# Interleaving the adaLN modulation weight loads with the input-projection blocks: load order, PSUM banks and staging buffers of the trunk

A Trainium2 kernel in raw Bass, reviewed for correctness before it was run.

## The reference

~~~python
import jax, jax.numpy as jnp
from jax import lax
import numpy as np
D_MODEL = 1024
BATCH = 1
SEQ = 256
DEPTH = 1
DEC_BATCH = 8
DEC_SEQ = 1
PAST_LEN = 2048
PAGE_SIZE = 128
POOL_WIDTH = 1024
POOL_WINDOWS = (2, 4, 8, 16)
POOL_GROUPS = len(POOL_WINDOWS)
POOL_GROUP_WIDTH = POOL_WIDTH // POOL_GROUPS
POOL_BUF = max(POOL_WINDOWS) - 1
RET_HEADS = 4
RET_QK_DIM = D_MODEL // RET_HEADS
RET_V_DIM = 2 * D_MODEL // RET_HEADS
RET_QK_WIDTH = RET_HEADS * RET_QK_DIM
RET_V_WIDTH = RET_HEADS * RET_V_DIM
RET_CHUNK = 128
ROPE_BASE = 10000.0
IN_SIZES = (POOL_WIDTH, RET_QK_WIDTH, RET_QK_WIDTH, RET_V_WIDTH, RET_V_WIDTH, D_MODEL, D_MODEL)
IN_WIDTH = sum(IN_SIZES)
IN_SPLITS = tuple(int(s) for s in np.cumsum(IN_SIZES)[:-1])
N_EXPERTS = 32
TOP_K = 4
D_EXPERT = D_MODEL
SWIGLU_LIMIT = 7.0
SWIGLU_ALPHA = 1.702
N_MOD = 6
EPS = 1e-6
kernel_name = "pool_retention_moe_adaln_decode_step"
def rmsnorm(x, g=None):
    xf = x.astype(jnp.float32)
    y = xf * lax.rsqrt(jnp.mean(xf * xf, axis=-1, keepdims=True) + EPS)
    if g is not None:
        y = y * g.astype(jnp.float32)
    return y.astype(x.dtype)
def retention_log_decay():
    return jnp.log(1.0 - jnp.power(2.0, -5.0 - jnp.arange(RET_HEADS, dtype=jnp.float32)))
def rotary(x, pos):
    half = x.shape[-1] // 2
    inv = jnp.power(ROPE_BASE, -jnp.arange(half, dtype=jnp.float32) / half)
    ang = pos.astype(jnp.float32)[:, None] * inv[None, :]
    cos, sin = jnp.cos(ang), jnp.sin(ang)
    x1, x2 = x[..., :half], x[..., half:]
    return jnp.concatenate([x1 * cos - x2 * sin, x2 * cos + x1 * sin], axis=-1)
def pool_mixer(u, buf, pos0, w_pool, pool_scale):
    T = u.shape[1]
    L = POOL_BUF
    ext = jnp.concatenate([buf.astype(jnp.float32), u.astype(jnp.float32)], axis=1)
    cs = jnp.concatenate([jnp.zeros_like(ext[:, :1]), jnp.cumsum(ext, axis=1)], axis=1)
    end = cs[:, L + 1:L + 1 + T]
    pos = pos0 + jnp.arange(T, dtype=jnp.int32)
    outs = []
    for gi, w in enumerate(POOL_WINDOWS):
        sl = slice(gi * POOL_GROUP_WIDTH, (gi + 1) * POOL_GROUP_WIDTH)
        start = cs[:, L + 1 - w:L + 1 - w + T, sl]
        cnt = jnp.minimum(w, pos + 1).astype(jnp.float32)[None, :, None]
        pooled = (end[..., sl] - start) / cnt - ext[:, L:, sl]
        outs.append(jnp.einsum('btc,cd->btd', pooled, w_pool[gi].astype(jnp.float32)))
    y = jnp.concatenate(outs, axis=-1) * pool_scale.astype(jnp.float32)
    new_buf = ext[:, -L:]
    return y.astype(u.dtype), new_buf
def retention_block(q, k, v, S, log_gamma):
    C = q.shape[2]
    i = jnp.arange(C, dtype=jnp.float32)
    diff = i[:, None] - i[None, :]
    lg = log_gamma[:, None, None]
    decay = jnp.where(diff[None] >= 0, jnp.exp(lg * jnp.maximum(diff, 0.0)[None]), 0.0)
    scores = jnp.einsum('bhid,bhjd->bhij', q, k) * decay[None]
    q_dec = q * jnp.exp(log_gamma[:, None] * (i + 1.0)[None])[None, :, :, None]
    o = jnp.einsum('bhij,bhjv->bhiv', scores, v) + jnp.einsum('bhid,bhdv->bhiv', q_dec, S)
    k_dec = k * jnp.exp(log_gamma[:, None] * (C - 1.0 - i)[None])[None, :, :, None]
    S_new = jnp.exp(log_gamma * C)[None, :, None, None] * S + jnp.einsum('bhjd,bhjv->bhdv', k_dec, v)
    return o, S_new
def retention(q, k, v, S0, log_gamma):
    B, H, T, _ = q.shape
    C = RET_CHUNK if T % RET_CHUNK == 0 else T
    NC = T // C
    def to_chunks(a):
        return jnp.moveaxis(a.reshape(B, H, NC, C, a.shape[-1]), 2, 0)
    def step(S, qkv):
        qc, kc, vc = qkv
        o, S = retention_block(qc, kc, vc, S, log_gamma)
        return S, o
    S, o = lax.scan(step, S0, (to_chunks(q), to_chunks(k), to_chunks(v)))
    o = jnp.moveaxis(o, 0, 2).reshape(B, H, T, -1)
    return o, S
def token_mixer(h, pool_buf, ret_state, pos0, w_in, w_pool, pool_scale, w_up_pool, w_up_ret, w_out):
    B, T, _ = h.shape
    proj = h @ w_in
    u, q, k, v, g_ret, g_a, g_b = jnp.split(proj, IN_SPLITS, axis=-1)
    y_a, new_buf = pool_mixer(u, pool_buf, pos0, w_pool, pool_scale)
    pos = pos0 + jnp.arange(T, dtype=jnp.int32)
    def heads(a, d):
        return jnp.transpose(a.astype(jnp.float32).reshape(B, T, RET_HEADS, d), (0, 2, 1, 3))
    qh = rotary(heads(q, RET_QK_DIM), pos)
    kh = rotary(heads(k, RET_QK_DIM), pos) * (RET_QK_DIM ** -0.5)
    vh = heads(v, RET_V_DIM)
    o, S_new = retention(qh, kh, vh, ret_state.astype(jnp.float32), retention_log_decay())
    o = rmsnorm(o)
    o = jnp.transpose(o, (0, 2, 1, 3)).reshape(B, T, RET_V_WIDTH)
    y_b = (jax.nn.silu(g_ret.astype(jnp.float32)) * o).astype(h.dtype)
    merged = jax.nn.sigmoid(g_a) * (y_a @ w_up_pool) + jax.nn.sigmoid(g_b) * (y_b @ w_up_ret)
    return merged @ w_out, new_buf, S_new
def moe(h, w_router, b_router, w_expert_in, b_expert_in, w_expert_out, b_expert_out):
    B, T, D = h.shape
    xf = h.reshape(B * T, D)
    logits = (xf @ w_router + b_router).astype(jnp.float32)
    top_val, top_idx = lax.top_k(logits, TOP_K)
    top_w = jax.nn.softmax(top_val, axis=-1)
    comb = jnp.sum(jax.nn.one_hot(top_idx, N_EXPERTS, dtype=jnp.float32) * top_w[..., None], axis=1)
    y = jnp.zeros((B * T, D), jnp.float32)
    for e in range(N_EXPERTS):
        hh = (xf @ w_expert_in[e] + b_expert_in[e]).astype(jnp.float32)
        gate = jnp.minimum(hh[:, :D_EXPERT], SWIGLU_LIMIT)
        lin = jnp.clip(hh[:, D_EXPERT:], -SWIGLU_LIMIT, SWIGLU_LIMIT)
        act = ((lin + 1.0) * gate * jax.nn.sigmoid(SWIGLU_ALPHA * gate)).astype(h.dtype)
        y = y + comb[:, e:e + 1] * (act @ w_expert_out[e] + b_expert_out[e]).astype(jnp.float32)
    return y.astype(h.dtype).reshape(B, T, D)
def layer(x, c, pool_buf, ret_state, pos0, w_ada, b_ada, norm1_g, w_in, w_pool, pool_scale,
          w_up_pool, w_up_ret, w_out, norm2_g, w_router, b_router,
          w_expert_in, b_expert_in, w_expert_out, b_expert_out):
    mod = jax.nn.silu(c) @ w_ada + b_ada
    sh1, sc1, gt1, sh2, sc2, gt2 = jnp.split(mod[:, None, :], N_MOD, axis=-1)
    h = rmsnorm(x, norm1_g) * (1.0 + sc1) + sh1
    mix, new_buf, new_state = token_mixer(h, pool_buf, ret_state, pos0, w_in, w_pool, pool_scale,
                                          w_up_pool, w_up_ret, w_out)
    x = x + gt1 * mix
    h = rmsnorm(x, norm2_g) * (1.0 + sc2) + sh2
    x = x + gt2 * moe(h, w_router, b_router, w_expert_in, b_expert_in, w_expert_out, b_expert_out)
    return x, new_buf, new_state
def setup_inputs(seed: int = 0) -> dict:
    key = jax.random.key(seed)
    ks = jax.random.split(key, 24)
    f32 = jnp.float32
    D, E, F = D_MODEL, N_EXPERTS, D_EXPERT
    def nrm(k, shape, scale):
        return jax.random.normal(k, shape, f32) * scale
    return {
        "x_prompt": nrm(ks[0], (BATCH, SEQ, D), 1.0),
        "x_sample": nrm(ks[1], (DEC_BATCH, DEC_SEQ, D), 1.0),
        "c_prompt": nrm(ks[2], (BATCH, D), 1.0),
        "c_sample": nrm(ks[3], (DEC_BATCH, D), 1.0),
        "state_pool": nrm(ks[4], (DEPTH, DEC_BATCH, POOL_BUF, POOL_WIDTH), 1.0),
        "state_ret": nrm(ks[5], (DEPTH, DEC_BATCH, RET_HEADS, RET_QK_DIM, RET_V_DIM), 1.0),
        "w_ada": nrm(ks[6], (DEPTH, D, N_MOD * D), 0.5 * D ** -0.5),
        "b_ada": nrm(ks[7], (DEPTH, N_MOD * D), 0.02),
        "norm1_g": 1.0 + nrm(ks[8], (DEPTH, D), 0.1),
        "w_in": nrm(ks[9], (DEPTH, D, IN_WIDTH), D ** -0.5),
        "w_pool": nrm(ks[10], (DEPTH, POOL_GROUPS, POOL_GROUP_WIDTH, POOL_GROUP_WIDTH), POOL_GROUP_WIDTH ** -0.5),
        "pool_scale": 1.0 + nrm(ks[11], (DEPTH, POOL_WIDTH), 0.1),
        "w_up_pool": nrm(ks[12], (DEPTH, POOL_WIDTH, D), POOL_WIDTH ** -0.5),
        "w_up_ret": nrm(ks[13], (DEPTH, RET_V_WIDTH, D), RET_V_WIDTH ** -0.5),
        "w_out": nrm(ks[14], (DEPTH, D, D), D ** -0.5),
        "norm2_g": 1.0 + nrm(ks[15], (DEPTH, D), 0.1),
        "w_router": nrm(ks[16], (DEPTH, D, E), D ** -0.5),
        "b_router": nrm(ks[17], (DEPTH, E), 0.01),
        "w_expert_in": nrm(ks[18], (DEPTH, E, D, 2 * F), D ** -0.5),
        "b_expert_in": nrm(ks[19], (DEPTH, E, 2 * F), 0.01),
        "w_expert_out": nrm(ks[20], (DEPTH, E, F, D), F ** -0.5),
        "b_expert_out": nrm(ks[21], (DEPTH, E, D), 0.01),
        "final_norm_g": 1.0 + nrm(ks[22], (D,), 0.1),
    }
def reference(x_prompt, x_sample, c_prompt, c_sample, state_pool, state_ret,
              w_ada, b_ada, norm1_g, w_in, w_pool, pool_scale, w_up_pool, w_up_ret, w_out,
              norm2_g, w_router, b_router, w_expert_in, b_expert_in, w_expert_out, b_expert_out,
              final_norm_g):
    xp, xs = x_prompt, x_sample
    pool_p, ret_p, pool_s, ret_s = [], [], [], []
    for l in range(DEPTH):
        weights = (w_ada[l], b_ada[l], norm1_g[l], w_in[l], w_pool[l], pool_scale[l],
                   w_up_pool[l], w_up_ret[l], w_out[l], norm2_g[l], w_router[l], b_router[l],
                   w_expert_in[l], b_expert_in[l], w_expert_out[l], b_expert_out[l])
        buf0 = jnp.zeros((xp.shape[0], POOL_BUF, POOL_WIDTH), jnp.float32)
        S0 = jnp.zeros((xp.shape[0], RET_HEADS, RET_QK_DIM, RET_V_DIM), jnp.float32)
        xp, nb_p, ns_p = layer(xp, c_prompt, buf0, S0, 0, *weights)
        xs, nb_s, ns_s = layer(xs, c_sample, state_pool[l], state_ret[l], PAST_LEN, *weights)
        pool_p.append(nb_p.astype(x_prompt.dtype))
        ret_p.append(ns_p.astype(x_prompt.dtype))
        pool_s.append(nb_s.astype(state_pool.dtype))
        ret_s.append(ns_s.astype(state_ret.dtype))
    y_prompt = rmsnorm(xp, final_norm_g)
    y_sample = rmsnorm(xs, final_norm_g)
    new_pool_prompt = jnp.stack(pool_p, axis=0)
    new_ret_prompt = jnp.stack(ret_p, axis=0)
    new_pool_sample = jnp.stack(pool_s, axis=0)
    new_ret_sample = jnp.stack(ret_s, axis=0)
    return (y_prompt, y_sample, new_pool_prompt, new_ret_prompt, new_pool_sample, new_ret_sample)
_drawn_inputs = setup_inputs
def setup_inputs(seed=0):
    import zlib
    import numpy as np
    out = dict(_drawn_inputs(seed))
    spreads = {}
    factors = {'pool_scale': 2.763, 'b_router': 7.716, 'b_expert_in': 29.991, 'b_expert_out': 36.611}
    for name, (base, spread) in spreads.items():
        noise = np.random.default_rng([zlib.crc32(name.encode()), seed]).standard_normal(out[name].shape)
        drawn = base * np.exp(spread * noise) if base else spread * noise
        out[name] = __import__('jax').numpy.asarray(drawn.astype(out[name].dtype))
    for name, factor in factors.items():
        out[name] = (out[name] * factor).astype(out[name].dtype)
    return out
~~~

## The kernel before

This version passed the check below.

Parts that the change does not touch are left out, as marked.

~~~python
from contextlib import ExitStack
import numpy as np
import concourse.bass as bass
from concourse import mybir
F32 = mybir.dt.float32
F32R = mybir.dt.float32r
BF16 = mybir.dt.bfloat16
U32 = mybir.dt.uint32
I32 = mybir.dt.int32
ALU = mybir.AluOpType
ACT = mybir.ActivationFunctionType
AX = mybir.AxisListType.X
P = 128
D = 1024
KC = D // P
TP, TS = 256, 8
T = TP + TS
NB = 1 + TS
COL = 512
HEADS, QK, VD = 4, 256, 512
IN_W = 9 * D
NCH = IN_W // P
U0, Q0, K0, V0, G0, GA0, GB0 = 0, 8, 16, 24, 40, 56, 64
WINDOWS = (2, 4, 8, 16)
BUF = 15
E = 32
TOPK = 4
LIMIT, ALPHA, EPS = 7.0, 1.702, 1e-6
PAST = 2048
GROUP = 32
ADA_CHUNKS = 12
ADA_FIRST = 4
IN_BLOCKS = IN_W // COL
RING = 3
PAD = 16
EXT = PAD + TP
POOL_GW = D // len(WINDOWS)
SMALL_LOADS = 9
SKIP = 4096.0
GAMMA = [float(np.exp(np.log(np.float32(1) - np.float32(2) ** np.float32(-5 - h)))) for h in range(HEADS)]
TILES = [(0, P), (P, P), (TP, TS)]
CONST = {}
_at = 0
for _name, _w in [("ident", P), ("iota", P), ("selc", T), ("tokv", 4), ("eye96", 36),
                  ("ones", P), ("upper", P), ("cos", T), ("sin", T), ("decay", HEADS * TP), ("kdecay", 2 * HEADS),
                  ("sel", TS * P), ("eye8", TS * TS), ("cntinv", 4 * TP)]:
    CONST[_name] = (_at, _w)
    _at += _w
CONST_W = _at
def constant_table():
# ... lines 51 to 67 left out
    put("eye8", np.tile(np.eye(TS).reshape(1, -1), (P, 1)))
    put("iota", np.tile(np.arange(P), (P, 1)))
    put("cntinv", np.tile(np.stack([1.0 / np.minimum(w, np.arange(TP) + 1) for w in WINDOWS]).reshape(1, -1), (P, 1)))
    put("selc", np.concatenate([np.eye(NB)[:, :1].repeat(TP, 1), np.eye(NB)[:, 1:]], 1))
    put("tokv", np.arange(P)[:, None] + P * np.arange(4)[None, :])
    put("eye96", np.tile(np.eye(E), (3, 1)))
    return t
def trunk_kernel(nc, x_prompt, x_sample, c_prompt, c_sample, state_pool, state_ret, w_ada, b_ada, norm1_g, w_in,
# ... lines 76 to 78 left out
    h2_rows = nc.dram_tensor("h2_rows", (T, D), F32, kind="Internal").ap()
    x1_rows = nc.dram_tensor("x1_rows", (T, D), F32, kind="Internal").ap()
    expert_rows = nc.dram_tensor("expert_rows", (T * TOPK, D), F32, kind="Internal").ap()
    ctx = ExitStack()
    with ctx:
        top = [(nc.sbuf_base + 63) // 64 * 64]
        def at(name, shape, offset, dt=F32):
            return nc.alloc_sbuf_tensor_at(name, shape, dt, offset=offset)
        def size(shape, dt=F32):
            return (int(np.prod(shape[1:])) * (2 if dt == BF16 else 4) + 31) // 32 * 32
        def new(name, shape, dt=F32):
            t = at(name, shape, top[0], dt)
            top[0] += size(shape, dt)
            return t
        dead_at = top[0] + 4 * CONST["ones"][0]
        ct = new("ct", [P, CONST_W])
        xT = new("xT", [P, KC, T])
        vecT = new("vecT", [P, 72])
        modT = new("modT", [P, 48, NB])
        scale1 = new("scale1", [P, KC, NB])
        scale2 = new("scale2", [P, KC, NB])
        rstd = new("rstd", [P, T])
        sq = new("sq", [P, 2, T])
        u_tail = new("u_tail", [P, KC, BUF + TS])
        outer_sum = new("outer_sum", [P, KC, TS])
        dead_end = top[0]
        ring = [new(f"ring{s}", [P, KC, COL]) for s in range(RING)]
        work = top[0]
        projT = new("projT", [P, NCH, T])
        h_at = top[0]
        hT = new("hT", [P, KC, T])
        v_at = top[0]
        vtok = new("vtok", [P, 3, HEADS * VD])
        misc = top[0]
        top[0] += 2 * 4096
        scoresT = new("scoresT", [P, 2, TP + P])
        s_stage = new("s_stage", [P, 2, VD])
        q_mask = new("q_mask", [P, 2 * HEADS, TS, TS])
        assert top[0] <= nc.sbuf_usable_end, (top[0], nc.sbuf_usable_end)
        xtok = at("xtok", [P, 3, D], v_at)
        rows72 = at("rows72", [72, P], v_at + 12288)
        crow = at("crow", [NB, D], v_at + 12800)
        csil = at("csil", [NB, D], v_at + 16896)
        cT = at("cT", [P, KC, GROUP], v_at + 20992)
        ext = at("ext", [P, KC, EXT], v_at)
        sum2 = at("sum2", [P, KC, EXT], v_at + size([P, KC, EXT]))
        sum4 = at("sum4", [P, 6, EXT], v_at + 2 * size([P, KC, EXT]))
        o_rows = at("o_rows", [TS, HEADS * VD], v_at)
        o_sq = at("o_sq", [P, 4, T], v_at + 8192)
        up_a = at("up_a", [P, T], v_at + 12544)
        up_b = at("up_b", [P, T], v_at + 13696)
        mod_stage = at("mod_stage", [P, 3, COL], work)
        spool = at("spool", [TS * BUF, D], h_at)
        rot_a = at("rot_a", [P, HEADS, T], h_at)
        rot_b = at("rot_b", [P, HEADS, T], h_at + size([P, HEADS, T]))
        kdec = at("kdec", [P, 2, D], h_at)
        extS = at("extS", [P, KC, TS, 16], misc)
        u_rows = at("u_rows", [BUF + TS, D], misc + 4096)
        outer = at("outer", [P, 2, 2, VD], misc)
        mergedT = projT[:, K0:K0 + KC, :]
        top[0] = work
        moe_ring = list(ring) + [new(f"moe_ring{s}", [P, KC, COL]) for s in range(3, 6)]
        moe_ring_at = [dead_end + s * size([P, KC, COL]) for s in range(6)]
        moe5_at = top[0] - size([P, KC, COL])
        xg_at = top[0]
        xg = new("xg", [P, D])
        xgT_at = top[0]
        xgT_hi = new("xgT_hi", [P, 2, KC, P], F32R)
        xgT_lo = new("xgT_lo", [P, 2, KC, P], F32R)
        w_hi = [at(f"w_hi{i}", [P, KC // 2, COL], dead_at + i * size([P, KC // 2, COL]), F32R) for i in range(3)]
        assert dead_at + 3 * size([P, KC // 2, COL]) <= dead_end
        w_hi.append(new("w_hi3", [P, KC // 2, COL], F32R))
        w_lo = [at(f"w_lo{s}", [P, KC, COL], moe_ring_at[s], F32R) for s in range(4)]
        actT = new("actT", [P, KC, P])
        act_at = top[0]
        act = new("act", [P, 2, COL])
        glu_g = new("glu_g", [P, COL])
        glu_l = new("glu_l", [P, COL])
        glu_s = new("glu_s", [P, COL])
        ostage_at = top[0]
        ostage = new("ostage", [P, 2, D])
        bsplit = new("bsplit", [96, 2 * D], BF16)
# ... lines 161 to 196 left out
        ps = ctx.enter_context(nc.psum_tensor("ps", [P, 8, 512], F32))
# ... lines 198 to 202 left out
        def over(ap, n):
            return ap.unsqueeze(1).broadcast_to([ap.shape[0], n, ap.shape[1]])
        def each(ap, n):
            return ap.unsqueeze(2).broadcast_to([ap.shape[0], ap.shape[1], n])
        def sem(name):
            return ctx.enter_context(nc.semaphore(name))
# ... lines 209 to 242 left out
        h2_copied = [sem("h2_copied0"), sem("h2_copied1")]
        route_in, bias_in, logit_ready, mask_sum = sem("route_in"), sem("bias_in"), sem("logit_ready"), sem("mask_sum")
        routes_ready, exp_in, exp_out, ranked = sem("routes_ready"), sem("exp_in"), sem("exp_out"), sem("ranked")
        prep_ready, comb_turned, bias_split = sem("prep_ready"), sem("comb_turned"), sem("bias_split")
        moe_loaded = [sem(f"moe_loaded{s}") for s in range(6)]
        picked_ready, slots_ready, slots_taken = sem("picked_ready"), sem("slots_ready"), sem("slots_taken")
        slots_settled = sem("slots_settled")
        bias_sel_ready, xg_loaded, xg_turned, xg_taken = sem("bias_sel_ready"), sem("xg_loaded"), sem("xg_turned"), sem("xg_taken")
        hidden_ready, glu_ready, sig_ready, act_ready = sem("hidden_ready"), sem("glu_ready"), sem("sig_ready"), sem("act_ready")
        act_turned, act_taken = sem("act_turned"), sem("act_taken")
        eo_ready, eo_taken, eo_stored, rows_free = sem("eo_ready"), sem("eo_taken"), sem("eo_stored"), sem("rows_free")
        moe_step, pool_pace, rank_step = sem("moe_step"), sem("pool_pace"), sem("rank_step")
        pe_pace, sp_pace = sem("pe_pace"), sem("sp_pace")
        rows_in, bo_ready, gt_ready, y_step = sem("rows_in"), sem("bo_ready"), sem("gt_ready"), sem("y_step")
        gates_turned, y_sumsq, y_std, y_ready, y_stored = sem("gates_turned"), sem("y_sumsq"), sem("y_std"), sem("y_ready"), sem("y_stored")
        def ada_chunk(n):
            flat = ring[n % RING][:].rearrange("p k n -> p (k n)")
            return flat.rearrange("p (k n) -> p k n", n=2 * D) if n < ADA_FIRST else flat
        def ada_source(n):
            if n < ADA_FIRST:
                return w_ada[0].rearrange("(k p) n -> p k n", p=P)[:, 2 * n:2 * n + 2, 0:2 * D]
            k = n - ADA_FIRST
            return w_ada[0, k * P:(k + 1) * P, 2 * D:6 * D]
        block = ctx.enter_context(nc.Block())
        @block.sync
        def _(sp):
            def columns(w, c):
                return w.rearrange("(k p) n -> p k n", p=P)[:, :, c * COL:(c + 1) * COL]
            def columns_at(w, c):
                return w.rearrange("(k p) n -> p k n", p=P)[:, :, bass.ds(c * COL, COL)]
            sp.wait_ge(small_in, 16 * SMALL_LOADS)
            for n in range(ADA_CHUNKS):
                if n >= RING:
                    sp.wait_ge(ada_ready, n - RING + 1)
                sp.dma_start(ada_chunk(n), ada_source(n)).then_inc(loaded[n % RING], 16)
            for s in range(RING):
                sp.wait_ge(ada_ready, ADA_CHUNKS - RING + 1 + s)
                sp.dma_start(ring[s][:], columns(w_in[0], s)).then_inc(loaded[s], 16)
            with sp.Fori(1, IN_BLOCKS // RING) as i:
                for s in range(RING):
                    sp.wait_ge(in_ready[3], i * RING + (s - 2))
                    sp.dma_start(ring[s][:], columns_at(w_in[0], i * RING + s)).then_inc(loaded[s], 16)
            for b in range(TS):
                s = b % RING
                if b < RING:
                    sp.wait_ge(in_ready[3], IN_BLOCKS - RING + 1 + b)
                else:
                    sp.wait_ge(s_stored[s], 16 * (b // RING))
                    sp.wait_ge(so_done, HEADS * (b - RING + 1))
                sp.dma_start(ring[s][:], state_ret[0, b].rearrange("h (c p) v -> p (h c) v", p=P)).then_inc(loaded[s], 16)
            late = [("pool", w_pool[0].rearrange("g (c p) n -> p (g c) n", p=P))]
            for c in range(2):
                late.append(("up", columns(w_up_pool[0], c)))
                for r in range(2):
                    late.append(("up", columns(w_up_ret[0, r * D:(r + 1) * D], c)))
            late += [("out", columns(w_out[0], c)) for c in range(2)]
            freed = {3: (mix_ready, KC), 4: (up_ready, 4), 5: (up_ready, 4), 6: (up_ready, 4), 7: (up_ready, 8), 8: (up_ready, 8)}
            for j, (kind, src) in enumerate(late):
                n = TS + j
                s = n % RING
                if j < RING:
                    sp.wait_ge(s_stored[s], 16 * (n // RING))
                    sp.wait_ge(so_done, HEADS * (n - RING + 1))
                else:
                    sp.wait_ge(*freed[j])
                dst = ring[s][:]
                if kind == "pool":
                    dst = ring[s][:].rearrange("p k n -> p (k n)")[:, 0:KC * POOL_GW].rearrange("p (k n) -> p k n", n=POOL_GW)
                sp.dma_start(dst, src).then_inc(loaded[s], 16)
            def hidden(s, q, e):
                c = (0, 2, 1, 3)[s]
                sp.wait_ge(hidden_ready, 4 * q + (s + 5))
                sp.dma_start(moe_ring[s][:], columns(w_expert_in[0, bass.ds(e, 1)].rearrange("a k n -> (a k) n"), c)).then_inc(moe_loaded[s], 16)
            def outward(h, m, e):
                if h == 1:
                    sp.wait_ge(bias_split, 1)
                sp.wait_ge(eo_ready, 2 * m + (h + 1))
                sp.dma_start(moe_ring[4 + h][:], columns(w_expert_out[0, bass.ds(e, 1)].rearrange("a k n -> (a k) n"), h)).then_inc(moe_loaded[4 + h], 16)
            sp.wait_ge(out_ready, KC)
            sp.wait_ge(x1_ready, KC)
# ... lines 323 to 357 left out
        def _(pe):
            def turn(out, in_):
                return nc.tensor.transpose(out, in_, ident[0:in_.shape[0], 0:in_.shape[0]])
            pe.sem_inc(hidden_ready, 8)
# ... lines 362 to 365 left out
            pe.wait_ge(small_in, 16 * SMALL_LOADS)
            turn(ps[:, 6, 0:72], rows72[:]).then_inc(vec_turned, 1)
            for k in range(KC):
                if k >= 2:
                    pe.wait_ge(x_copied, k - 1)
                for t, (t0, n) in enumerate(TILES):
                    mm = turn(ps[:, k % 2, t0:t0 + n], xtok[0:n, t, k * P:(k + 1) * P])
                mm.then_inc(x_turned, 1)
            for g in range(2):
                for k in range(4):
                    mm = turn(ps[:, 2 + g, k * 120:(k + 1) * 120], spool[:, (4 * g + k) * P:(4 * g + k + 1) * P])
                mm.then_inc(pool_turned, 1)
            pe.wait_ge(c_silu, 1)
            for k in range(KC):
                mm = turn(ps[:, 7, k * NB:(k + 1) * NB], csil[:, k * P:(k + 1) * P])
            mm.then_inc(c_turned, 1)
            def sum_squares(base):
                for k in range(KC):
                    pe.wait_ge(sq_ready, base + k + 1)
                    nc.tensor.matmul(ps[:, 6, 0:T], ones, sq[:, k % 2, :], start=(k == 0), stop=(k == KC - 1)).then_inc(sq_summed, 1)
            pe.wait_ge(vec_copied, 1)
            sum_squares(0)
            pe.wait_ge(c_copied, 1)
            pe.wait_ge(x_copied, KC)
            pe.wait_ge(pool_copied, 2)
            def ada_rows(n):
                pe.wait_ge(loaded[n % RING], 16 * (n // RING + 1))
                chunk = ada_chunk(n)
                if n < ADA_FIRST:
                    for j in range(2):
                        k = 2 * n + j
                        for g in range(4):
                            mm = nc.tensor.matmul(ps[GROUP * g:GROUP * (g + 1), 0, :], cT[:, k, :], chunk[:, j, g * COL:(g + 1) * COL],
                                                  start=(k == 0), stop=(k == KC - 1))
                else:
                    k = n - ADA_FIRST
                    for half in range(2):
                        for g in range(4):
                            c = 4 * half + g
                            mm = nc.tensor.matmul(ps[GROUP * g:GROUP * (g + 1), 1 + half, :], cT[:, k, :], chunk[:, c * COL:(c + 1) * COL],
                                                  start=(k == 0), stop=(k == KC - 1))
                mm.then_inc(ada_ready, 1)
            def ada_columns(b):
                pe.wait_ge(ada_staged, b + 1)
                for j in range(4):
                    mm = turn(ps[:, 3 + b, j * P:(j + 1) * P], mod_stage[:, b, j * P:(j + 1) * P])
                mm.then_inc(ada_turned, 1)
            for n in range(ADA_CHUNKS):
                ada_rows(n)
                if n == ADA_FIRST:
                    ada_columns(0)
            ada_columns(1)
            ada_columns(2)
            pe.wait_ge(h_ready, KC + 1)
            with pe.Fori(0, IN_BLOCKS // RING) as i:
                for s in range(RING):
                    pe.wait_ge(loaded[s], i * 16 + (ADA_CHUNKS // RING + 1) * 16)
                    for j in range(4):
                        pe.wait_ge(in_taken[j], i * RING + (s + 1))
                        for k in range(KC):
                            mm = nc.tensor.matmul(ps[:, j, 0:T], ring[s][:, k, j * P:(j + 1) * P], hT[:, k, :], start=(k == 0), stop=(k == KC - 1))
                        mm.then_inc(in_ready[j], 1)
            for j in range(4):
                pe.wait_ge(in_taken[j], IN_BLOCKS + 1)
            pe.wait_ge(pool_done, 1)
            for g in range(2):
                for k in range(4):
                    mm = turn(ps[0:BUF + TS, g, k * P:(k + 1) * P], u_tail[:, 4 * g + k, :])
                mm.then_inc(tail_turned, 1)
            for g in range(12):
                c4, t = g // 3, g % 3
                t0, n = TILES[t]
                if g >= 4:
                    pe.wait_ge(v_copied, g - 3)
                for k in range(4):
                    mm = turn(ps[0:n, 4 + g % 4, k * P:(k + 1) * P], projT[:, V0 + 4 * c4 + k, t0:t0 + n])
                mm.then_inc(v_turned, 1)
            pe.wait_ge(k_rotated, 1)
            for g in range(4):
                t, hp = g // 2, g % 2
                if g >= 2:
                    pe.wait_ge(k_copied, 2 * (g - 1))
                for k in range(4):
                    mm = turn(ps[:, 2 + g % 2, k * P:(k + 1) * P], projT[:, K0 + 4 * hp + k, t * P:(t + 1) * P])
                mm.then_inc(k_turned, 1)
            pe.wait_ge(q_rotated, 1)
            pe.wait_ge(tail_copied, 2)
            def scores(h):
                if h >= 2:
                    pe.wait_ge(score_taken, 2 * (h - 1))
                for t, cols, at0 in ((0, TP, 0), (1, P, TP)):
                    for c in range(2):
                        mm = nc.tensor.matmul(ps[:, h % 2, at0:at0 + cols], projT[:, K0 + 2 * h + c, t * P:(t + 1) * P],
                                              projT[:, Q0 + 2 * h + c, TP - cols:TP], start=(c == 0), stop=(c == 1))
                mm.then_inc(scored, 1)
# ... lines 461 to 463 left out
            for h in range(HEADS):
# ... lines 465 to 467 left out
                for c in range(4):
# ... lines 469 to 471 left out
                    cols = slice(h * VD + c * P, h * VD + (c + 1) * P)
                    nc.tensor.matmul(ps[:, 4 + n % 2, 0:TP], vtok[:, 0, cols], scoresT[:, h % 2, 0:TP], start=True, stop=True)
                    nc.tensor.matmul(ps[:, 4 + n % 2, P:TP], vtok[:, 1, cols], scoresT[:, h % 2, TP:TP + P],
                                     start=False, stop=True, skip_group_check=True).then_inc(o_ready, 1)
# ... lines 476 to 502 left out
            nload = [16 * ((ADA_CHUNKS + IN_BLOCKS) // RING + (TS + j) // RING + 1) for j in range(9)]
            pe.wait_ge(loaded[nslot[0]], nload[0])
            pe.wait_ge(pooled_s, 1)
            pe.wait_ge(so_rows, 4)
# ... lines 507 to 527 left out
            for j in range(2):
                for i in range(3):
                    pe.wait_ge(loaded[nslot[1 + 3 * j + i]], nload[1 + 3 * j + i])
                a, b0, b1 = (ring[nslot[1 + 3 * j + i]] for i in range(3))
                for m in range(4):
# ... lines 533 to 542 left out
            for j in range(2):
                pe.wait_ge(loaded[nslot[7 + j]], nload[7 + j])
                for m in range(4):
                    n = 4 * j + m
# ... lines 547 to 562 left out
            rows_of(xT, x1_turned, x1_copied)
            pe.wait_ge(h_ready, 2 * (KC + 1))
            pe.wait_ge(route_in, 32)
            for t, (t0, n) in enumerate(TILES):
# ... lines 567 to 603 left out
            def hidden(q, s, par):
# ... lines 605 to 614 left out
                c = (0, 2, 1, 3)[s]
                nc.tensor.matmul(ps[:, s, :], bias_sel[:, par, :], bsplit[:, c * COL:(c + 1) * COL], start=False, stop=True).then_inc(hidden_ready, 1)
            def turn_hidden(m):
                for g in range(2):
# ... lines 619 to 674 left out
        def _(act_e):
# ... lines 676 to 704 left out
            def modulate(h, scale, shift0, count):
                act_e.wait_ge(normed, count)
                for k in range(KC):
                    nc.scalar.activation(h[:, k, 0:TP], h[:, k, 0:TP], ACT.Identity, bias=modT[:, shift0 + k, 0:1],
                                         scale=scale[:, k, 0:1]).then_inc(h_ready, 1)
            act_e.wait_ge(x_copied, KC)
            squares(0)
# ... lines 712 to 714 left out
            with act_e.Fori(0, IN_BLOCKS // RING) as i:
                for s in range(RING):
                    for j in (0, 2):
                        act_e.wait_ge(in_ready[j], i * RING + (s + 1))
                        nc.scalar.copy(projT[:, bass.ds((i * RING + s) * 4 + j, 1), :].rearrange("p a t -> p (a t)"), ps[:, j, 0:T]).then_inc(in_taken[j], 1)
            act_e.wait_ge(pool_done, 1)
            for g in range(12):
                c4, t = g // 3, g % 3
                n = TILES[t][1]
                act_e.wait_ge(v_turned, g + 1)
                nc.scalar.copy(vtok[0:n, t, c4 * COL:(c4 + 1) * COL], ps[0:n, 4 + g % 4, :]).then_inc(v_copied, 1)
            for j in range(4):
                act_e.wait_ge(in_taken[j], IN_BLOCKS + 1)
            nc.scalar.activation(projT[:, G0:G0 + 16, :], projT[:, G0:G0 + 16, :], ACT.Silu).then_inc(gates_ready, 1)
            nc.scalar.activation(projT[:, GA0:GA0 + 16, :], projT[:, GA0:GA0 + 16, :], ACT.Sigmoid).then_inc(gates_ready, 1)
# ... lines 730 to 758 left out
            for n in range(KC):
                act_e.wait_ge(mix_ready, n + 1)
                nc.scalar.activation(projT[:, Q0 + n, :], ps[:, n % 4, 0:T], ACT.Copy, scale=vecT[:, 64 + n:65 + n]).then_inc(mix_taken, 1)
            act_e.wait_ge(so_copied, 1)
            for h in range(HEADS):
# ... lines 764 to 774 left out
            def rows_out(dst, turned, copied):
                for g in range(0, 6, 2):
                    t, half = g // 2, g % 2
                    n = TILES[t][1]
                    act_e.wait_ge(turned, g + 1)
                    nc.scalar.copy(dst[0:n, t, half * COL:(half + 1) * COL], ps[0:n, g % 4, :]).then_inc(copied[0], 1)
            rows_out(rows, x1_turned, x1_copied)
            modulate(h2T, scale2, 24, 2)
# ... lines 783 to 795 left out
            for g in range(2):
                act_e.wait_ge(gates_turned, g + 1)
                nc.scalar.copy(gate_rows[:, g * COL:(g + 1) * COL], ps[0:NB, 6 + g, :]).then_inc(prep_ready, 1)
            act_e.sem_inc(eo_taken, 2)
            act_e.wait_ge(h2_stored, 32)
# ... lines 801 to 806 left out
            def high(q, j):
                s, half = j // 2, j % 2
                act_e.wait_ge(moe_loaded[s], 16 * q + 16)
                act_e.wait_ge(half_used, 8 * q + (j + 1))
                nc.scalar.copy(w_hi[j % 4][:], moe_ring[s][:, 4 * half:4 * half + 4, :]).then_inc(hi_ready, 1)
            def take_turned(m):
                act_e.wait_ge(act_turned, 2 * m + 1)
                act_e.wait_ge(eo_ready, 2 * m + 2)
                nc.scalar.copy(actT[:, 0:4, :], ps[:, 6, :].rearrange("p (k n) -> p k n", n=P)).then_inc(act_taken, 1)
            def weigh(m, par):
                act_e.wait_ge(eo_ready, 2 * m + 3)
                act_e.wait_ge(rows_free, m + 1)
                nc.scalar.activation(ostage[:, par, 0:COL], ps[:, 4, :], ACT.Copy, scale=slot_w[:, par, 0:1]).then_inc(eo_taken, 1)
            def sigmoid(q, hf):
                act_e.wait_ge(glu_ready, 2 * q + (hf + 1))
# ... lines 822 to 863 left out
        def _(dve):
            done = [0]
            def step(ins):
                done[0] += 1
                ins.then_inc(dve_step, 1)
                dve.wait_ge(dve_step, done[0])
            tt, ts, stt, cp = nc.vector.tensor_tensor, nc.vector.tensor_scalar, nc.vector.scalar_tensor_tensor, nc.vector.tensor_copy
            dve.wait_ge(vec_turned, 1)
            cp(vecT[:], ps[:, 6, 0:72]).then_inc(vec_copied, 1)
            dve.wait_ge(c_turned, 1)
            nc.vector.memset(cT[:], 0.0).then_inc(c_cleared, 1)
            dve.wait_ge(c_cleared, 1)
            cp(cT[:, :, 0:NB], ps[:, 7, 0:KC * NB].rearrange("p (k n) -> p k n", n=NB)).then_inc(c_copied, 1)
            def norm(h, base):
                dve.wait_ge(sq_summed, base + KC)
                ts(rstd[:], ps[:, 6, 0:T], 1.0 / D, EPS, ALU.mult, ALU.add).then_inc(var_ready, 1)
                dve.wait_ge(std_ready, base // KC + 1)
                step(nc.vector.reciprocal(rstd[:], rstd[:]))
                step(tt(h[:], xT[:], over(rstd[:], KC), ALU.mult))
            def modulate_samples(h, scale, shift0):
                step(tt(h[:, :, TP:T], h[:, :, TP:T], scale[:, :, 1:NB], ALU.mult))
                tt(h[:, :, TP:T], h[:, :, TP:T], modT[:, shift0:shift0 + KC, 1:NB], ALU.add).then_inc(h_ready, 1)
            dve.wait_ge(pool_turned, 2)
            dve.wait_ge(x_copied, KC)
            norm(hT, 0)
            dve.wait_ge(vec_copied, 1)
            def stage_rows(b, ready):
                dve.wait_ge(ada_ready, ready)
                cp(mod_stage[:, b, :], ps[:, b, :]).then_inc(ada_staged, 1)
            def take_columns(b):
                dve.wait_ge(ada_turned, b + 1)
                tt(modT[:, 16 * b:16 * b + 16, :].rearrange("p (g j) n -> p g j n", j=4),
                   ps[:, 3 + b, :].rearrange("p (j g n) -> p g j n", j=4, g=4)[:, :, :, 0:NB],
                   vecT[:, 16 * b:16 * b + 16].rearrange("p (g j) -> p g j", j=4).unsqueeze(3).broadcast_to([P, 4, 4, NB]),
                   ALU.add).then_inc(mod_ready, 1)
            stage_rows(0, ADA_FIRST)
            take_columns(0)
            stage_rows(1, ADA_CHUNKS)
            stage_rows(2, ADA_CHUNKS)
            take_columns(1)
            take_columns(2)
            dve.wait_ge(mod_ready, 3)
            stt(scale1[:], modT[:, 8:16, :], 1.0, each(vecT[:, 48:56], NB), ALU.add, ALU.mult).then_inc(normed, 1)
            step(stt(scale2[:], modT[:, 32:40, :], 1.0, each(vecT[:, 56:64], NB), ALU.add, ALU.mult))
            dve.wait_ge(normed, 1)
            modulate_samples(hT, scale1, 0)
            for j in (1, 3):
                dve.sem_inc(in_taken[j], 1)
            with dve.Fori(0, IN_BLOCKS // RING) as i:
                for s in range(RING):
                    for j in (1, 3):
                        dve.wait_ge(in_ready[j], i * RING + (s + 1))
                        cp(projT[:, bass.ds((i * RING + s) * 4 + j, 1), :].rearrange("p a t -> p (a t)"), ps[:, j, 0:T]).then_inc(in_taken[j], 1)
            for j in range(4):
                dve.wait_ge(in_taken[j], IN_BLOCKS + 1)
            for g in range(2):
                dve.wait_ge(tail_turned, g + 1)
                cp(u_rows[:, g * COL:(g + 1) * COL], ps[0:BUF + TS, g, :]).then_inc(tail_copied, 1)
            def rotate(first, scale, rotated):
                v = projT[:, first:first + KC, :].rearrange("p (h c) t -> p h c t", c=2)
                x1, x2 = v[:, :, 0, :], v[:, :, 1, :]
                cos, sin = over(const("cos"), HEADS), over(const("sin"), HEADS)
                stt(rot_a[:], x2, scale, sin, ALU.mult, ALU.mult).then_inc(dve_step, 1)
                stt(rot_b[:], x1, scale, sin, ALU.mult, ALU.mult).then_inc(dve_step, 1)
                done[0] += 2
                dve.wait_ge(dve_step, done[0])
                stt(x1, x1, scale, cos, ALU.mult, ALU.mult).then_inc(dve_step, 1)
                stt(x2, x2, scale, cos, ALU.mult, ALU.mult).then_inc(dve_step, 1)
                done[0] += 2
                dve.wait_ge(dve_step, done[0])
                tt(x1, x1, rot_a[:], ALU.subtract).then_inc(dve_step, 1)
# ... lines 935 to 943 left out
            dve.wait_ge(pool_done, 1)
            for g, w in enumerate(WINDOWS):
                sums = outer_sum[:, 2 * g:2 * g + 2, :]
                step(nc.vector.tensor_reduce(sums, extS[:, 2 * g:2 * g + 2, :, 16 - w:16], AX, ALU.add))
# ... lines 948 to 958 left out
            for h in range(HEADS):
                if h + 1 < HEADS:
                    take_scores(h + 1)
                for n in (2 * h, 2 * h + 1):
                    dve.wait_ge(state_ready, n + 1)
                    if n >= 2:
                        dve.wait_ge(state_stored[n % 2], 16 * (n // 2))
                    cp(s_stage[:, n % 2, :], ps[:, 6 + n % 2, :]).then_inc(state_taken, 1)
            for n in range(TS * HEADS):
                b, h = n // HEADS, n % HEADS
                if h == 0:
                    dve.wait_ge(loaded[b % RING], 16 * ((ADA_CHUNKS + IN_BLOCKS) // RING + b // RING + 1))
                dve.wait_ge(outer_ready, 2 * (n + 1))
                s = ring[b % RING][:, 2 * h:2 * h + 2, :]
                stt(s, s, GAMMA[h], outer[:, n % 2], ALU.mult, ALU.add).then_inc(s_updated, 1)
            dve.wait_ge(so_done, TS * HEADS)
            for h in range(HEADS):
                cp(o_rows[:, h * VD:(h + 1) * VD], ps[0:TS, h, :]).then_inc(so_rows, 1)
            dve.wait_ge(so_turned, 1)
            cp(projT[:, V0:V0 + 16, TP:T], ps[:, 6, 0:16 * TS].rearrange("p (c t) -> p c t", t=TS)).then_inc(so_copied, 1)
            dve.wait_ge(o_summed, HEADS)
            ts(o_sq[:], ps[:, 4:8, 0:T], 1.0 / VD, EPS, ALU.mult, ALU.add).then_inc(o_var, 1)
# ... lines 981 to 1013 left out
            def rows_out(dst, turned, copied):
                for g in range(1, 6, 2):
                    t, half = g // 2, g % 2
                    n = TILES[t][1]
                    dve.wait_ge(turned, g + 1)
                    cp(dst[0:n, t, half * COL:(half + 1) * COL], ps[0:n, g % 4, :]).then_inc(copied[1], 1)
            dve.wait_ge(sq_summed, 2 * KC)
            norm(h2T, KC)
# ... lines 1022 to 1067 left out
            def choose(q, e):
                for t in range(3):
                    ts(picked[:, t, :], const("iota"), rankm[:, t, bass.ds(e, 1)], None, ALU.is_equal).then_inc(picked_ready, 1)
            def take_slots(q):
                dve.wait_ge(slots_ready, q + 1)
                cp(slot_t[:], ps[:, 4, 0:1]).then_inc(slots_taken, 1)
                cp(slot_new[:], ps[:, 4, 0:3]).then_inc(slots_taken, 1)
            def settle_slots(q, par):
                dve.wait_ge(slots_taken, 2 * q + 2)
                dve.wait_ge(rows_free, q + 1)
                ts(slot_u[:, par, :], slot_new[:, 1:2], SKIP, None, ALU.add).then_inc(slots_settled, 1)
                cp(slot_w[:, par, :], slot_new[:, 2:3]).then_inc(slots_settled, 1)
                dve.wait_ge(slots_settled, 2 * q + 2)
            def take_gathered(q, par):
# ... lines 1082 to 1090 left out
            def take_turned(m):
                dve.wait_ge(act_turned, 2 * m + 2)
                dve.wait_ge(eo_ready, 2 * m + 2)
                cp(actT[:, 4:8, :], ps[:, 7, :].rearrange("p (k n) -> p k n", n=P)).then_inc(act_taken, 1)
            def weigh(m, par):
                dve.wait_ge(eo_ready, 2 * m + 4)
                dve.wait_ge(rows_free, m + 1)
                ts(ostage[:, par, COL:D], ps[:, 5, :], slot_w[:, par, 0:1], None, ALU.mult).then_inc(eo_taken, 1)
            def swiglu(q, hf):
                b = 2 * hf
# ... lines 1101 to 1105 left out
                dve.wait_ge(moe_step, 4 * q + (2 * hf + 1))
                stt(glu_l[:], glu_l[:], 1.0, glu_g[:], ALU.add, ALU.mult).then_inc(moe_step, 1)
                dve.wait_ge(moe_step, 4 * q + (2 * hf + 2))
                dve.wait_ge(sig_ready, 2 * q + (hf + 1))
# ... lines 1110 to 1174 left out
        def _(pool):
# ... lines 1176 to 1180 left out
            tt, ts, cp = nc.gpsimd.tensor_tensor, nc.gpsimd.tensor_scalar, nc.gpsimd.tensor_copy
            pool.wait_ge(h_ready, KC + 1)
            step(nc.gpsimd.memset(ext[:, :, 0:PAD], 0.0))
            for j in range(4):
                pool.wait_ge(in_taken[j], 3)
            step(cp(ext[:, :, PAD:EXT], projT[:, U0:U0 + KC, 0:TP]))
            step(cp(u_tail[:], projT[:, U0:U0 + KC, T - BUF - TS:T]))
# ... lines 1188 to 1201 left out
            for b in range(TS):
                pool.wait_ge(s_updated, HEADS * (b + 1))
                pool.dma_start(new_ret_sample[0, b].rearrange("h (c p) v -> p (h c) v", p=P), ring[b % RING][:]).then_inc(s_stored[b % RING], 16)
            pool.sem_inc(rows_free, 2)
            pool.wait_ge(routes_ready, 1)
# ... lines 1207 to 1209 left out
            def bias_column(q, e, par):
                pool.wait_ge(hidden_ready, 4 * q + 4)
                pace()
                cp(bias_sel[:, par, :], const("eye96", 96)[:, bass.ds(e, 1)].broadcast_to([96, P])).then_inc(bias_sel_ready, 1)
            def gather(q):
                pool.wait_ge(slots_taken, 2 * q + 2)
# ... lines 1216 to 1246 left out
_INS = ["x_prompt", "x_sample", "c_prompt", "c_sample", "state_pool", "state_ret", "w_ada", "b_ada", "norm1_g", "w_in",
        "w_pool", "pool_scale", "w_up_pool", "w_up_ret", "w_out", "norm2_g", "w_router", "b_router", "w_expert_in",
        "b_expert_in", "w_expert_out", "b_expert_out", "final_norm_g"]
_OUTS = [(1, TP, D), (TS, 1, D), (1, 1, BUF, D), (1, 1, HEADS, QK, VD), (1, TS, BUF, D), (1, TS, HEADS, QK, VD)]
def kernel(**inputs):
# ... lines 1252 to 1257 left out
    for name, a in [(n, inputs[n]) for n in _INS] + [("consts", constant_table())]:
        a = _np.ascontiguousarray(a)
        arrays[f"in_{name}_dram"] = a
        args.append(nc.dram_tensor(f"in_{name}_dram", a.shape, _mybir.dt.from_np(a.dtype), kind="ExternalInput").ap())
    for i, shape in enumerate(_OUTS):
        args.append(nc.dram_tensor(f"out_{i}_dram", shape, F32, kind="ExternalOutput").ap())
# ... lines 1264 to 1267 left out
~~~

## The change

The change hides the load of the remaining adaLN weights behind the input projection. Only the first four `w_ada` chunks, which give shift 1 and scale 1, run before the projection. The other eight are slotted in, one after every two `w_in` blocks, through the same three-slot ring. The adaLN accumulators move to banks 4 to 6 so that banks 0 to 3 stay free for the projection. Staging, transposing and adding the last two thirds of the modulation moves to after the projection loop.

~~~diff
--- before.py
+++ after.py
@@ -29,8 +29,9 @@
 PAST = 2048
 GROUP = 32
 ADA_CHUNKS = 12
 ADA_FIRST = 4
+ADA_TURNED = (7, 2, 3)
 IN_BLOCKS = IN_W // COL
 RING = 3
 PAD = 16
 EXT = PAD + TP
@@ -111,8 +112,9 @@
         vtok = new("vtok", [P, 3, HEADS * VD])
         misc = top[0]
         top[0] += 2 * 4096
         scoresT = new("scoresT", [P, 2, TP + P])
+        s_stage_at = top[0]
         s_stage = new("s_stage", [P, 2, VD])
         q_mask = new("q_mask", [P, 2 * HEADS, TS, TS])
         assert top[0] <= nc.sbuf_usable_end, (top[0], nc.sbuf_usable_end)
         xtok = at("xtok", [P, 3, D], v_at)
@@ -126,9 +128,9 @@
         o_rows = at("o_rows", [TS, HEADS * VD], v_at)
         o_sq = at("o_sq", [P, 4, T], v_at + 8192)
         up_a = at("up_a", [P, T], v_at + 12544)
         up_b = at("up_b", [P, T], v_at + 13696)
-        mod_stage = at("mod_stage", [P, 3, COL], work)
+        mod_stage = [at("mod_stage0", [P, COL], work)] + [at(f"mod_stage{b}", [P, COL], s_stage_at + 2048 * (b - 1)) for b in (1, 2)]
         spool = at("spool", [TS * BUF, D], h_at)
         rot_a = at("rot_a", [P, HEADS, T], h_at)
         rot_b = at("rot_b", [P, HEADS, T], h_at + size([P, HEADS, T]))
         kdec = at("kdec", [P, 2, D], h_at)
@@ -254,10 +256,14 @@
         moe_step, pool_pace, rank_step = sem("moe_step"), sem("pool_pace"), sem("rank_step")
         pe_pace, sp_pace = sem("pe_pace"), sem("sp_pace")
         rows_in, bo_ready, gt_ready, y_step = sem("rows_in"), sem("bo_ready"), sem("gt_ready"), sem("y_step")
         gates_turned, y_sumsq, y_std, y_ready, y_stored = sem("gates_turned"), sem("y_sumsq"), sem("y_std"), sem("y_ready"), sem("y_stored")
-        def ada_chunk(n):
-            flat = ring[n % RING][:].rearrange("p k n -> p (k n)")
+        order = [("ada", n) for n in range(ADA_FIRST)]
+        for n in range(ADA_FIRST, ADA_CHUNKS):
+            order += [("in", 2 * (n - ADA_FIRST)), ("in", 2 * (n - ADA_FIRST) + 1), ("ada", n)]
+        order += [("in", IN_BLOCKS - 2), ("in", IN_BLOCKS - 1)]
+        def ada_chunk(at_load, n):
+            flat = ring[at_load % RING][:].rearrange("p k n -> p (k n)")
             return flat.rearrange("p (k n) -> p k n", n=2 * D) if n < ADA_FIRST else flat
         def ada_source(n):
             if n < ADA_FIRST:
                 return w_ada[0].rearrange("(k p) n -> p k n", p=P)[:, 2 * n:2 * n + 2, 0:2 * D]
@@ -267,25 +273,26 @@
         @block.sync
         def _(sp):
             def columns(w, c):
                 return w.rearrange("(k p) n -> p k n", p=P)[:, :, c * COL:(c + 1) * COL]
-            def columns_at(w, c):
-                return w.rearrange("(k p) n -> p k n", p=P)[:, :, bass.ds(c * COL, COL)]
             sp.wait_ge(small_in, 16 * SMALL_LOADS)
-            for n in range(ADA_CHUNKS):
-                if n >= RING:
-                    sp.wait_ge(ada_ready, n - RING + 1)
-                sp.dma_start(ada_chunk(n), ada_source(n)).then_inc(loaded[n % RING], 16)
-            for s in range(RING):
-                sp.wait_ge(ada_ready, ADA_CHUNKS - RING + 1 + s)
-                sp.dma_start(ring[s][:], columns(w_in[0], s)).then_inc(loaded[s], 16)
-            with sp.Fori(1, IN_BLOCKS // RING) as i:
-                for s in range(RING):
-                    sp.wait_ge(in_ready[3], i * RING + (s - 2))
-                    sp.dma_start(ring[s][:], columns_at(w_in[0], i * RING + s)).then_inc(loaded[s], 16)
+            for at_load, (kind, n) in enumerate(order):
+                s = at_load % RING
+                if at_load >= RING:
+                    before, m = order[at_load - RING]
+                    if before == "ada":
+                        sp.wait_ge(ada_ready, m + 1)
+                    else:
+                        sp.wait_ge(in_ready[3], m + 1)
+                if kind == "ada":
+                    sp.dma_start(ada_chunk(at_load, n), ada_source(n)).then_inc(loaded[s], 16)
+                else:
+                    sp.dma_start(ring[s][:], columns(w_in[0], n)).then_inc(loaded[s], 16)
             for b in range(TS):
                 s = b % RING
-                if b < RING:
+                if b == 0:
+                    sp.wait_ge(ada_ready, ADA_CHUNKS)
+                elif b < RING:
                     sp.wait_ge(in_ready[3], IN_BLOCKS - RING + 1 + b)
                 else:
                     sp.wait_ge(s_stored[s], 16 * (b // RING))
                     sp.wait_ge(so_done, HEADS * (b - RING + 1))
@@ -387,47 +394,48 @@
             sum_squares(0)
             pe.wait_ge(c_copied, 1)
             pe.wait_ge(x_copied, KC)
             pe.wait_ge(pool_copied, 2)
-            def ada_rows(n):
-                pe.wait_ge(loaded[n % RING], 16 * (n // RING + 1))
-                chunk = ada_chunk(n)
+            def ada_rows(at_load, n):
+                pe.wait_ge(loaded[at_load % RING], 16 * (at_load // RING + 1))
+                chunk = ada_chunk(at_load, n)
                 if n < ADA_FIRST:
                     for j in range(2):
                         k = 2 * n + j
                         for g in range(4):
-                            mm = nc.tensor.matmul(ps[GROUP * g:GROUP * (g + 1), 0, :], cT[:, k, :], chunk[:, j, g * COL:(g + 1) * COL],
+                            mm = nc.tensor.matmul(ps[GROUP * g:GROUP * (g + 1), 4, :], cT[:, k, :], chunk[:, j, g * COL:(g + 1) * COL],
                                                   start=(k == 0), stop=(k == KC - 1))
                 else:
                     k = n - ADA_FIRST
                     for half in range(2):
                         for g in range(4):
                             c = 4 * half + g
-                            mm = nc.tensor.matmul(ps[GROUP * g:GROUP * (g + 1), 1 + half, :], cT[:, k, :], chunk[:, c * COL:(c + 1) * COL],
+                            mm = nc.tensor.matmul(ps[GROUP * g:GROUP * (g + 1), 5 + half, :], cT[:, k, :], chunk[:, c * COL:(c + 1) * COL],
                                                   start=(k == 0), stop=(k == KC - 1))
                 mm.then_inc(ada_ready, 1)
             def ada_columns(b):
                 pe.wait_ge(ada_staged, b + 1)
                 for j in range(4):
-                    mm = turn(ps[:, 3 + b, j * P:(j + 1) * P], mod_stage[:, b, j * P:(j + 1) * P])
+                    mm = turn(ps[:, ADA_TURNED[b], j * P:(j + 1) * P], mod_stage[b][:, j * P:(j + 1) * P])
                 mm.then_inc(ada_turned, 1)
-            for n in range(ADA_CHUNKS):
-                ada_rows(n)
-                if n == ADA_FIRST:
-                    ada_columns(0)
-            ada_columns(1)
-            ada_columns(2)
-            pe.wait_ge(h_ready, KC + 1)
-            with pe.Fori(0, IN_BLOCKS // RING) as i:
-                for s in range(RING):
-                    pe.wait_ge(loaded[s], i * 16 + (ADA_CHUNKS // RING + 1) * 16)
+            for at_load, (kind, n) in enumerate(order):
+                if kind == "ada":
+                    ada_rows(at_load, n)
+                    if n == ADA_FIRST - 1:
+                        ada_columns(0)
+                        pe.wait_ge(h_ready, KC + 1)
+                else:
+                    s = at_load % RING
+                    pe.wait_ge(loaded[s], 16 * (at_load // RING + 1))
                     for j in range(4):
-                        pe.wait_ge(in_taken[j], i * RING + (s + 1))
+                        pe.wait_ge(in_taken[j], n + 1)
                         for k in range(KC):
                             mm = nc.tensor.matmul(ps[:, j, 0:T], ring[s][:, k, j * P:(j + 1) * P], hT[:, k, :], start=(k == 0), stop=(k == KC - 1))
                         mm.then_inc(in_ready[j], 1)
             for j in range(4):
                 pe.wait_ge(in_taken[j], IN_BLOCKS + 1)
+            ada_columns(1)
+            ada_columns(2)
             pe.wait_ge(pool_done, 1)
             for g in range(2):
                 for k in range(4):
                     mm = turn(ps[0:BUF + TS, g, k * P:(k + 1) * P], u_tail[:, 4 * g + k, :])
@@ -440,8 +448,9 @@
                 for k in range(4):
                     mm = turn(ps[0:n, 4 + g % 4, k * P:(k + 1) * P], projT[:, V0 + 4 * c4 + k, t0:t0 + n])
                 mm.then_inc(v_turned, 1)
             pe.wait_ge(k_rotated, 1)
+            pe.wait_ge(mod_ready, 3)
             for g in range(4):
                 t, hp = g // 2, g % 2
                 if g >= 2:
                     pe.wait_ge(k_copied, 2 * (g - 1))
@@ -888,24 +897,19 @@
             norm(hT, 0)
             dve.wait_ge(vec_copied, 1)
             def stage_rows(b, ready):
                 dve.wait_ge(ada_ready, ready)
-                cp(mod_stage[:, b, :], ps[:, b, :]).then_inc(ada_staged, 1)
+                cp(mod_stage[b][:], ps[:, 4 + b, :]).then_inc(ada_staged, 1)
             def take_columns(b):
                 dve.wait_ge(ada_turned, b + 1)
                 tt(modT[:, 16 * b:16 * b + 16, :].rearrange("p (g j) n -> p g j n", j=4),
-                   ps[:, 3 + b, :].rearrange("p (j g n) -> p g j n", j=4, g=4)[:, :, :, 0:NB],
+                   ps[:, ADA_TURNED[b], :].rearrange("p (j g n) -> p g j n", j=4, g=4)[:, :, :, 0:NB],
                    vecT[:, 16 * b:16 * b + 16].rearrange("p (g j) -> p g j", j=4).unsqueeze(3).broadcast_to([P, 4, 4, NB]),
                    ALU.add).then_inc(mod_ready, 1)
             stage_rows(0, ADA_FIRST)
             take_columns(0)
-            stage_rows(1, ADA_CHUNKS)
-            stage_rows(2, ADA_CHUNKS)
-            take_columns(1)
-            take_columns(2)
-            dve.wait_ge(mod_ready, 3)
+            dve.wait_ge(mod_ready, 1)
             stt(scale1[:], modT[:, 8:16, :], 1.0, each(vecT[:, 48:56], NB), ALU.add, ALU.mult).then_inc(normed, 1)
-            step(stt(scale2[:], modT[:, 32:40, :], 1.0, each(vecT[:, 56:64], NB), ALU.add, ALU.mult))
             dve.wait_ge(normed, 1)
             modulate_samples(hT, scale1, 0)
             for j in (1, 3):
                 dve.sem_inc(in_taken[j], 1)
@@ -915,8 +919,14 @@
                         dve.wait_ge(in_ready[j], i * RING + (s + 1))
                         cp(projT[:, bass.ds((i * RING + s) * 4 + j, 1), :].rearrange("p a t -> p (a t)"), ps[:, j, 0:T]).then_inc(in_taken[j], 1)
             for j in range(4):
                 dve.wait_ge(in_taken[j], IN_BLOCKS + 1)
+            stage_rows(1, ADA_CHUNKS)
+            stage_rows(2, ADA_CHUNKS)
+            take_columns(1)
+            take_columns(2)
+            dve.wait_ge(mod_ready, 3)
+            step(stt(scale2[:], modT[:, 32:40, :], 1.0, each(vecT[:, 56:64], NB), ALU.add, ALU.mult))
             for g in range(2):
                 dve.wait_ge(tail_turned, g + 1)
                 cp(u_rows[:, g * COL:(g + 1) * COL], ps[0:BUF + TS, g, :]).then_inc(tail_copied, 1)
             def rotate(first, scale, rotated):
~~~

## The check

The check is the build for the chip, then a run in the instruction-level simulator with its race detector on. The run must end, and the outputs must be finite and agree with the reference within bounds. The ways it can end:

A. it passes
B. a data race: two accesses to the same memory (SBUF, PSUM or DRAM) that nothing orders, a PSUM bank conflict among them
C. a semaphore race: a wait that different increments can meet, or an increment or clear that is not ordered with a wait and can change what the wait sees
D. deadlock or hang: instructions wait on each other for ever, whether the build finds the cycle, the simulator stops, or the run times out
E. NaN or inf turns up in an output or on the way
F. wrong values: finite, but they differ from the reference by more than the check allows
G. a read of memory that was never written or still holds another tile's data, or an access out of bounds
H. the build refuses the kernel: no space, an operand or instruction that the hardware rules do not allow, or a check of the builder such as low-precision accumulation
I. the chip stops the program with an error

## The review, before the run

**Ring and `loaded` counts.** `order` has 4 + 8·3 + 2 = 30 entries, so each slot gets 10 loads. This equals `(ADA_CHUNKS + IN_BLOCKS) // RING`, so the later waits still hold. From load 6 on, ada chunks use slot 0 and `w_in` blocks use slots 1 and 2. Each reload waits on the consumer of `order[at_load - RING]`, through `ada_ready >= m + 1` or `in_ready[3] >= m + 1`. State load b=0 follows ada 11 (load 27) and waits `ada_ready >= 12`. Loads b=1 and b=2 wait 17 and 18, which match blocks 16 and 17. Safe.

**Progress.** PE waits `in_taken[j] >= n + 1`, the same values as the old loop. After ada 3 it waits `ada_staged >= 1` and `h_ready >= KC + 1`. Both now need only the first third of the modulation, and DVE waits `mod_ready >= 1`. No cycle found.

**PSUM.**
- Bank 7 is rewritten after `c_copied`.
- Bank 6 held the sum of squares. DVE reads it in `norm(hT, 0)`, before `stage_rows(0)` and before `h_ready`, and PE waits for both before ada 4.
- The accumulators in banks 5 and 6 stay open across projection matmuls in banks 0 to 3. The Trainium skill's PSUM page says a starting matmul clears bits only in its own bank and quadrants, so the sums survive.
- Turns into banks 2 and 3 come after `in_taken >= 19`. The k turns that reuse them wait on the new `mod_ready >= 3`.
- The v turns into banks 5 and 6 follow `ada_staged >= 3`.

**Staging.** `mod_stage[0]` lies over projT chunks 0 and 1. Those are written only after `in_ready`, which follows the turn on PE. `mod_stage[1]` and `mod_stage[2]` use `s_stage`, whose real first write comes much later. Safe.

**Lifetime of `cT`: the least trusted place.** `cT` is the stationary operand of every `ada_rows` matmul. It used to be dead before the projection began. It is now read by ada 4 to 11, between projection blocks, up to block 15. Its address did not move: `cT = at("cT", [P, KC, GROUP], v_at + 20992)`, 1024 bytes, so 20992 to 22016 from `v_at`.

The Pool engine's scratch shares that region. `size([P, KC, EXT])` is 8·272·4 = 8704. `ext` covers 0 to 8704 and `sum2` covers 8704 to 17408. `sum4`, `[P, 6, EXT]`, covers 17408 to 23936. `cT` therefore lies inside rows 3 and 4 of `sum4`.

Pool starts this work early: `pool.wait_ge(in_taken[j], 3)` is the initial credit plus two blocks, which is when the U chunks exist. It then copies `ext` and `u_tail` and goes on to the window sums. The visible gates before them are `h_ready` and `in_taken >= 3`. Neither says anything about `ada_ready` beyond the first four chunks. The window-sum lines are not shown, but they are unchanged. Their inputs are the U chunks, so they have no reason to wait for ada 11.

In the old order `in_taken >= 3` implied that all twelve ada chunks had finished, because PE ran them first. That implied order is gone. PE reads `cT` for ada 4 right after block 1, while Pool is released by that same block to write `sum4`. No semaphore orders the two, in either direction. If the write lands first, the remaining ada chunks multiply by pooling sums, and shift 2, scale 2 and both gates are wrong. The race detector should report the SBUF overlap before any output is compared.

`vtok` also covers `cT`, but ACT writes it only after `v_turned`, which follows the last ada chunk on PE. Safe.

**Numerics and shapes.** The accumulation order per modulation column is unchanged. The `ADA_TURNED` indexing agrees on PE and DVE.

Chances: A 5%, B 86%, C 1%, D 2%, E 1%, F 4%, G 0%, H 1%, I 0%.

Forecast: B

## The result

The version failed with a data race.

~~~text
RaceCondition: Single-core race (core 0)
WRITE(sum4_75) without proper synchronization with prior op READ(cT_72) which is PE instruction #157, but this WRITE is only synchronized with PE instructions through #149.
Prior Instruction I-615 :  PE Matmult out=[dt.float32@ps_set+396288:[[4096, 32], [1, 512]]] in=[dt.float32@ring0_59_set+3584:[[4096, 128], [1, 512]], dt.float32@cT_72_set:[[256, 128], [1, 32]]] start_tensor_calc=True stop_tensor_calc=False tile_size=(128, 32) tile_position=(0, 96)  update:S[ada_ready]++1
Current Instruction I-5136 :  PL TensorTensor wait:S[pool_step]>=5 out=[dt.float32@sum4_75_set+3:[[1632, 128], [272, 6], [1, 269]]] in=[dt.float32@sum2_74_set+547:[[2176, 128], [272, 6], [1, 269]], dt.float32@sum2_74_set+545:[[2176, 128], [272, 6], [1, 269]]] op=AluOpType.add  update:S[pool_step]++1
~~~

## The repair

A later version passed the same check. Against the failing version:

~~~diff
--- before.py
+++ after.py
@@ -106,28 +106,29 @@
         ring = [new(f"ring{s}", [P, KC, COL]) for s in range(RING)]
         work = top[0]
         projT = new("projT", [P, NCH, T])
         h_at = top[0]
         hT = new("hT", [P, KC, T])
         v_at = top[0]
         vtok = new("vtok", [P, 3, HEADS * VD])
         misc = top[0]
         top[0] += 2 * 4096
+        c_at = top[0]
         scoresT = new("scoresT", [P, 2, TP + P])
         s_stage_at = top[0]
         s_stage = new("s_stage", [P, 2, VD])
         q_mask = new("q_mask", [P, 2 * HEADS, TS, TS])
         assert top[0] <= nc.sbuf_usable_end, (top[0], nc.sbuf_usable_end)
         xtok = at("xtok", [P, 3, D], v_at)
         rows72 = at("rows72", [72, P], v_at + 12288)
         crow = at("crow", [NB, D], v_at + 12800)
         csil = at("csil", [NB, D], v_at + 16896)
-        cT = at("cT", [P, KC, GROUP], v_at + 20992)
+        cT = at("cT", [P, KC, GROUP], c_at)
         ext = at("ext", [P, KC, EXT], v_at)
         sum2 = at("sum2", [P, KC, EXT], v_at + size([P, KC, EXT]))
         sum4 = at("sum4", [P, 6, EXT], v_at + 2 * size([P, KC, EXT]))
         o_rows = at("o_rows", [TS, HEADS * VD], v_at)
         o_sq = at("o_sq", [P, 4, T], v_at + 8192)
         up_a = at("up_a", [P, T], v_at + 12544)
         up_b = at("up_b", [P, T], v_at + 13696)
         mod_stage = [at("mod_stage0", [P, COL], work)] + [at(f"mod_stage{b}", [P, COL], s_stage_at + 2048 * (b - 1)) for b in (1, 2)]
         spool = at("spool", [TS * BUF, D], h_at)
~~~

## Which parts matter

Each of these was run through the same check:

- only the part of the repair at lines 115 to 115 (from `scoresT = new("scoresT", [P, 2, TP + P])`) of the failing version: failed with a data race, as before

## Why

The fault is the pairing of the new `order` with an address that the change left alone: `cT = at("cT", [P, KC, GROUP], v_at + 20992)`.

**The overlap.** `sum4` starts at `v_at + 2 * size([P, KC, EXT])`, which is 17408 bytes past `v_at`, and holds 6·272 floats. `cT` starts 3584 bytes into it, so it covers elements 896 to 1151 of `sum4`, in rows 3 and 4. The reported write has the pattern `[272, 6], [1, 269]` from element 3, so it fills columns 3 to 271 of every row. The reported read takes 32 elements from the start of `cT`. They are elements 896 to 927, which are columns 80 to 111 of row 3. The bytes really coincide.

**The read.** The printed matmul writes at `ps_set+396288`. This is 96·4096 + 6·512, so partition 96, bank 6. It reads `ring0` at 3584 = 7·512 and has `start_tensor_calc=True`. In `ada_rows` only n = 4 (k = 0) with half = 1 and g = 3 gives that. It is the last of the eight matmuls of ada 4, the first chunk that now follows projection blocks.

**The missing order.** In `order`, ada 4 comes right after blocks 0 and 1. The Pool engine waits `pool.wait_ge(in_taken[j], 3)`, which is the initial credit plus those two blocks. That chain reaches back to the last matmul of block 1 on PE and no further. The message fits: synchronized through #149, read at #157, and #150 to #157 are the eight matmuls of ada 4 if the numbers count matmuls and transposes.

In the earlier version PE ran all twelve `ada_rows` before the first projection block. The same wait on `in_taken` therefore also implied that every read of `cT` was over. So did Pool's wait for `h_ready` to reach `KC + 1`, because DVE gave its increment of `h_ready` only after waiting for all twelve chunks in `stage_rows(1, ADA_CHUNKS)`. Neither wait named `cT`. The change removed both orders for ada 4 to 11.

**The repair.** `c_at = top[0]` records the address of `scoresT`, and `cT` is placed there. That is `v_at + 32768`, beyond `sum4`, which ends at `v_at + 23936`, and beyond the `misc` area. `cT` needs 1024 bytes and `scoresT` has 3072, so `cT` stays clear of `s_stage`, where `mod_stage[1]` and `mod_stage[2]` lie. PE computes the scores after the whole `order` loop in its own program order, so data that depends on them can reach `scoresT` only after the last read of `cT`.

This is a cure: the reported read and write no longer touch the same bytes, and Pool still starts early. The line that moves `cT` does the work. The run with only the part at line 115, which is the definition of `c_at`, failed with the same race, as an unused name must. The definition is needed only because the `cT` line uses it. The repair has no unrelated lines.

A wait in Pool for `ada_ready` to reach `ADA_CHUNKS` before the `sum4` writes should also order the two, at the price of starting the pooling later (not run).

**Not settled.** The Pool lines with the window sums are left out, so the reported write is known only from the message. The message lists the read as the prior operation, so that one read came before the write in the simulated run. Whether ada 5 to 11 would have read sums in place of `cT`, and how far the outputs would have been off, no run shows.

## On a chip

Yes, it can do harm. The page "Trainium Architecture — The Big Picture" of the Trainium skill says that engines run in parallel and that unsynchronised access to the same memory is a real hazard; by the code, a `sum4` write that lands before a later ada chunk makes PE use pooling sums as its stationary operand and spoils gate 1, shift 2, scale 2 and gate 2. Whether it happens in a given run depends on timing, and nothing shown measures it on a chip.

## The review in hindsight

The review was right in letter and in cause, and it named the two buffers that the tool reports. The deciding step was to ask of a buffer whose line was not in the diff whether its lifetime had changed: "It used to be dead before the projection began."

It then turned the address into a byte range, 20992 to 22016, set it against `sum4` at 17408 to 23936, and placed `cT` in rows 3 and 4. The printed write pattern covers those rows.

It also asked what the unchanged `pool.wait_ge(in_taken[j], 3)` used to imply and no longer does. It picked ada 4 after block 1 as the first exposed read, and the matmul in the message belongs to ada 4.

The window-sum lines of Pool are left out. The review said so and argued from their inputs that they had no reason to wait for ada 11. That was an inference, and the message bears it out. The review did not say that `h_ready` had carried the same order in the earlier version, but the forecast does not depend on that.

## What to carry to other kernels

When work is moved later, list every buffer that it reads, including those whose lines are unchanged, and compare their byte ranges with every other tensor placed over the same region. For each overlap, find the wait that orders the new last read before the next write. A wait that once covered it only indirectly, through program order on the reading engine or through another engine's waits, can stop covering it when that order or those waits change. Moving the buffer to bytes whose next writer is already ordered after the last read can remove such a race without adding a wait; the earlier users of those bytes have to be checked as well.
